# A change to a kernel

A Trainium2 kernel in raw Bass. Each change is traced through the code before it is run; then its result is given, and at the end why.

## The inputs

From the reference program:

~~~python
D_MODEL = 1024
BATCH = 1
SEQ = 256
DEPTH = 1
PLE_DIM = 256
EPS = 1e-6
GLA_HEADS = 4
GLA_DK = D_MODEL // 2 // GLA_HEADS
GLA_DV = D_MODEL // GLA_HEADS
GLA_RANK = 16
GLA_TAU = 16.0
GLA_CHUNK = 64
GLA_QK_W = GLA_HEADS * GLA_DK
GLA_V_W = GLA_HEADS * GLA_DV
ATT_GROUPS = ((128, 1), (512, 4), (2048, 16))
ATT_HEADS_PER_GROUP = 4
ATT_HEAD_DIM = 128
N_ATT_GROUPS = len(ATT_GROUPS)
N_ATT_HEADS = N_ATT_GROUPS * ATT_HEADS_PER_GROUP
ATT_W = ATT_HEADS_PER_GROUP * ATT_HEAD_DIM
ATT_BLOCK = 128
REL_BUCKETS = 32
REL_MAX_DIST = 2048
D_FF = 4 * D_MODEL
NEG_INF = -1e30
SPLIT_SIZES = (GLA_QK_W, GLA_QK_W, GLA_V_W, GLA_V_W, GLA_RANK,
               N_ATT_GROUPS * 3 * ATT_W, 2 * D_MODEL)
IN_COLS = sum(SPLIT_SIZES)
DEPTH_2 = 2
CHUNK = 64
N_MIXERS = 2
N_CONV_LAYERS = (DEPTH_2 + 1) // 2
N_MLA_LAYERS = DEPTH_2 // 2
D_FF_2 = 2816
FFN_RES_WEIGHT = 0.5
CONV_WIDTH = 31
N_HEADS = 8
QK_NOPE = 128
QK_ROPE = 64
V_HEAD = 128
Q_LORA = 512
KV_LORA = 256
Q_BLOCK = 128
def setup_inputs(seed=0):
    out = dict(first_inputs(seed))
    for name, value in second_inputs(seed + 1).items():
        if name != "x":
            out[name + "_2"] = value
    return out
def setup_inputs(seed=0):
    import zlib
    import numpy as np
    out = dict(_drawn_inputs(seed))
    spreads = {}
    factors = {'ln1': 3.483,
     'b_a': 3.555,
     'gla_gn': 7.559,
     'ln2': 3.054,
     'ln3': 54.508,
     'ffn_norm1_2': 5.117,
     'mix_norm_2': 4.343,
     'ffn_norm2_2': 5.973,
     'conv_norm_2': 4.15,
     'mla_q_norm_2': 8.0,
     'mla_kv_norm_2': 8.0,
     'final_norm_2': 8.084}
    for name, (base, spread) in spreads.items():
        noise = np.random.default_rng([zlib.crc32(name.encode()), seed]).standard_normal(out[name].shape)
        drawn = base * np.exp(spread * noise) if base else spread * noise
        out[name] = __import__('jax').numpy.asarray(drawn.astype(out[name].dtype))
    for name, factor in factors.items():
        out[name] = (out[name] * factor).astype(out[name].dtype)
    return out
~~~

## The kernel

This version passes the check below. Parts that the changes do not touch are left out, as marked.

~~~python
from contextlib import ExitStack
import numpy as np
import concourse.bass as bass
from concourse import mybir
F32 = mybir.dt.float32
F32R = mybir.dt.float32r
BF16 = mybir.dt.bfloat16
I32 = mybir.dt.int32
ACT = mybir.ActivationFunctionType
ALU = mybir.AluOpType
AX_X = mybir.AxisListType.X
P = 128
D = 1024
T = 256
NT = T // P
NC = D // P
EPS = 1e-6
W = 256
RING = 8
ROUND_AHEAD = 5
REST_AHEAD = 4
PLE = 256
GLA_H, GLA_DK, GLA_DV, GLA_RANK, GLA_CHUNK = 4, 128, 256, 16, 64
GLA_QK, GLA_V = GLA_H * GLA_DK, GLA_H * GLA_DV
ATT_GROUPS = ((128, 1), (512, 4), (2048, 16))
ATT_G, ATT_H, HD = 3, 4, 128
ATT_W = ATT_H * HD
REL_BUCKETS, REL_MAX_DIST = 32, 2048
NEG = -1e30
FF1, FF2 = 4 * D, 2816
CONV_W = 31
MLA_H, NOPE, ROPE, VH, Q_LORA, KV_LORA = 8, 128, 64, 128, 512, 256
MLA_CHUNK = 64
ROPE_THETA = 10000.0
BIAS_N = 384
SHIFTED = T + CONV_W - 1
COL_HA = 2 * GLA_QK + 2 * GLA_V
COL_ATT = COL_HA + GLA_RANK
COL_GATE = COL_ATT + ATT_G * 3 * ATT_W
GAINS = (("ln1", 8), ("ln2", 8), ("ln3", 8), ("gla_gn", 8), ("ln_f", 8), ("ffn_norm1_2", 16),
# ... lines 41 to 46 left out
GAIN_N = _n
COPIES = [(h, q) for h in range(4) for q in range(4)]
COPIES_ACT, COPIES_DVE, COPIES_POOL = COPIES[0:5], COPIES[5:12], COPIES[12:16]
SILENT = ("conv", "ffn1_up0", )
ATT_AT = {2: (64, 68, 72), 0: (32, 36, 44), 1: (40, 48, 56)}
GLA_AT = {("gla_k", 0): "z", ("gla_k", 1): "log", ("gla_v", 0): "cum", ("gla_v", 1): "q'", ("gla_v", 2): "kdec",
          ("gla_v", 3): "scores", ("att_q2", 0): "upd0", ("att_q2", 1): "upd2", ("att_k2", 0): "o",
          ("att_k2", 1): "on0", ("att_v2", 0): "on1", ("att_v2", 1): "oT", ("att_q0", 0): "og0", ("att_q0", 1): "og1"}
WIDE = (["gla_q", "gla_k", "gla_v", "mlp1", "mlp2"] + [f"att_{w}{g}" for w in "qkv" for g in range(3)]
# ... lines 56 to 70 left out
def rope_table():
    half = ROPE // 2
    freq = (ROPE_THETA ** (-2.0 * np.arange(half) / ROPE)).astype(np.float32)
    out = np.zeros((P, 1 + P), np.float32)
    for m in range(P):
        out[m, 0] = freq[m % half]
        if m % ROPE < half:
            out[m + half, 1 + m] = -1.0
        else:
            out[m - half, 1 + m] = 1.0
    return out
def lin(const, coeff, i):
    return const if i is None or coeff == 0 else i * coeff + const
class Phase:
    def __init__(self, name, src, groups, kns, moving, evac, layout="F", width=W, loop=None):
        self.name, self.src, self.groups, self.kns = name, src, groups, kns
        self.moving, self.evac, self.layout, self.width, self.loop = moving, evac, layout, width, loop
        self.k0 = [sum(kns[:j]) for j in range(len(kns))]
    def segments(self):
        if self.loop is None:
            yield list(range(self.groups)), None
            return
        first, per, turns = self.loop
        yield list(range(first)), None
        yield list(range(first, first + per)), turns
        yield list(range(first + per * turns, self.groups)), None
    def halves(self, g):
        return self.name in WIDE and (g < self.groups - 1 or self.evac[0] in ("keep", "keep_tok"))
    def block(self, g, j):
        return self.block0 + g * len(self.kns) + j
def program(nc, a, out):
    with ExitStack() as ctx:
        def sb(name, shape, dt=F32):
            return ctx.enter_context(nc.sbuf_tensor(name, shape, dt))
        def sem(name):
            return ctx.enter_context(nc.semaphore(name))
        guard = nc.sbuf_tensor("plain", [P, 64, T], F32)
# ... lines 108 to 110 left out
        raw_guard = nc.sbuf_tensor("raw", [P, RING, 4, 2, W], F32)
# ... lines 112 to 122 left out
        sq = sb("sq", [P, 2, 2, T])
        gained = sb("gained", [P, 2, T])
        acc = sb("acc", [P, 2, T])
# ... lines 126 to 158 left out
        bias_dram = nc.dram_tensor("bias_rows", (ATT_G, ATT_H, BIAS_N), F32, kind="Internal").ap()
        ps = ctx.enter_context(nc.psum_tensor("ps", [P, 2, 2, 512], F32))
        misc = ctx.enter_context(nc.psum_tensor("misc", [P, 4, 512], F32))
        misc_flat = misc[:, :, :].rearrange("p a b -> p (a b)")
        def units(u, n=1):
            return plain[:, u:u + n, :] if u < 64 else extra[:, u - 64:u - 64 + n, :]
        def unit(u):
            return units(u)[:, 0, :]
        def flat(u, n=1):
            return plain[:, u:u + n, :].rearrange("p a b -> p (a b)")
        def bcast(ap, n):
            return ap.unsqueeze(1).to_broadcast([P, n, ap.shape[-1]])
        relout = flat(56, 5)[0:ATT_H, 0:ATT_G * BIAS_N]
        def rows(ap):
            return ap.rearrange("(k p) n -> p k n", p=P)
        def cols(ap, at=0, width=W):
            v = rows(ap)
            return lambda g, k, n: [(0, width, v[:, k:k + n, bass.ds(g * width + at, width)])]
        def pair_cols(a1, a2):
            v = rows(a1), rows(a2)
            return lambda g, k, n: [(0, W, v[g[1]][:, k:k + n, bass.ds(g[0] * W, W)])]
        def wide(ap, at, n):
            v = rows(ap)
            return lambda g, k, m: [(0, n, v[:, k:k + m, at:at + n])]
        def lora(ap, first, size, per_head, heads):
            v = ap.rearrange("(k p) h d -> p k h d", p=P)
            return lambda g, k, n: [(h * size, size, v[:, k:k + n, g * heads + h, first:first + size])
                                    for h in range(heads)]
        w_in = a["w_in"][0]
# ... lines 188 to 190 left out
        def from_xa(k):
            return xa[:, k, :, :]
        def from_parts(c):
            return lambda k: parts[:, c + k, :, :]
        phases = []
        def add(*args, **kw):
            phases.append(Phase(*args, **kw))
# ... lines 198 to 217 left out
        def ffn(w, i, nxt):
            add(f"{w}_up{i}", pair_cols(a[f"{w}_w1_2"][i], a[f"{w}_w3_2"][i]), 2 * FF2 // W, K8, from_xa,
                ("swiglu",), loop=(2, 4, 4))
            if nxt is None:
                add(f"{w}_down{i}", cols(a[f"{w}_w2_2"][i]), 4, K22, from_parts(0), ("out",), layout="T")
            else:
                add(f"{w}_down{i}", cols(a[f"{w}_w2_2"][i]), 4, K22, from_parts(0), ("resid", 0.5, nxt))
# ... lines 225 to 246 left out
        GATES = {"func": 1, "swiglu": 0.5, "glu": 0.5}
# ... lines 248 to 266 left out
        after = {"w_out": "mlp1", "mlp2": "w_pg", "pw2": "ffn2_up0", "ffn1_down0": "pw1", "ffn2_down0": "ffn1_up1",
                 "ffn1_down1": "mla_a", "w_o": "ffn2_up1"}
        norms, pairs, new_x_at, sums, told = {}, {}, {}, 0, 0
# ... lines 270 to 276 left out
        pair_of = {"w_out": "mlp1", "mlp2": "w_pg", "w_pp": "ln_f", "ffn1_down0": "pw1", "pw2": "ffn2_up0",
                   "ffn2_down0": "ffn1_up1", "ffn1_down1": "mla_a", "w_o": "ffn2_up1"}
# ... lines 279 to 284 left out
        def shifted(i):
            return flat(13 + 9 * (i % 2), 9)[:, 0:8 * SHIFTED].rearrange("p (c q t) -> p c q t", c=2, q=4)
        def shift_copy(i, h, q):
            at = CONV_W - 1 - h
            return shifted(i)[32 * h:32 * h + 32, :, q, at:at + T], glu[32 * q:32 * q + 32, i % 2, :, :]
        def conv_w(c):
            return flat(44 + 4 * c if c < 5 else 31 + 4 * (c - 5), 4).rearrange("p (m q n) -> p m q n", m=8, q=4)
# ... lines 292 to 294 left out
        def bias_of(h, t):
            b = sbias[:, h % 2, :, :]
            return bass.AP(b.tensor, b.offset + (t + 1) * P - 1, [list(b.ap[0]), [T, ATT_G], [-1, (t + 1) * P]])
        def softmax_places(ng, par):
            n, par = ng * P, par % 3
            at = par * 3 * P
            return (logit[:, at:at + n], logit[:, at + n:at + 3 * n], probT[:, at:at + n],
                    probT[:, at + n:at + 3 * n], stat[:, 8 * par:8 * par + 6])
        def logit_banks(ng, par):
            if ng == 1:
                return misc[:, par % 2, 0:P], misc[:, par % 2, P:3 * P]
            return misc[:, 0, 0:ng * P], misc_flat[:, 512:512 + 2 * ng * P]
        def probT_banks(ng, par):
            if ng == 1:
                return misc[:, 2 + par % 2, 0:P], misc[:, 2 + par % 2, P:3 * P]
            return logit_banks(ng, par)
# ... lines 311 to 338 left out
        squared = sem("squared")
        summed = sem("summed")
        norm_sum = sem("norm_sum")
# ... lines 342 to 353 left out
        def name_steps(engine, names):
            for n in names:
                order[engine][n] = len(order[engine]) + 1
        def heads(*stages):
            return [f"mla{i - late}.{name}" for i in range(MLA_H + 4) for name, late in stages if 0 <= i - late < MLA_H]
# ... lines 359 to 373 left out
        def pe_did(e, n):
            e.wait_ge(s_pe, order["pe"][n])
        def dv_did(e, n):
            e.wait_ge(s_dv, order["dv"][n])
        def ac_did(e, n):
            e.wait_ge(s_ac, order["ac"][n])
        def locate(s):
            return blocks[s]
# ... lines 382 to 422 left out
        def _(pe):
            mm = nc.tensor.matmul
            def product_group(p, g, i, per, first):
# ... lines 426 to 429 left out
                for j, kn in enumerate(p.kns):
                    s = p.block(g, j)
                    slot = s % RING
                    pe.wait_ge(lo_done, lin(s + 1, RING if i is not None else 0, i))
                    for kk in range(kn):
                        k = p.k0[j] + kk
# ... lines 436 to 439 left out
                        for c in range(p.width // P):
                            o = ps[:, bank, c, :]
                            st, en = k == 0, k == nk - 1
                            F = p.layout == "F"
# ... lines 444 to 457 left out
            def conv_sum(early):
                q = pairs["conv"][0]
                if early:
                    pe.wait_ge(val_done, by["pw1"].group0 + 7)
                    pe.wait_ge(summed, q + 3)
                else:
                    pe.wait_ge(squared, q + 4)
                for c in range(2):
                    last = mm(conv_ss, ones[:, :], acc[:, c, :] if early else sq[:, (q + 3) % 2, c, :],
                              start=early and c == 0, stop=not early and c == 1, skip_group_check=True)
                if not early:
                    last.then_inc(norm_sum, 1)
            def norm_sum_step(name, width=2, token=False):
                q, n = pairs[name]
                pe.wait_ge(summed, q + n)
                if norms[name] >= 1:
                    pe.wait_ge(norm_root, norms[name])
                for c in range(2):
                    last = mm(misc[:, 3, 0:T], ones[:, :], acc[:, c, :], start=(c == 0), stop=(c == 1),
                              skip_group_check=True)
                if token:
                    for t in range(NT):
                        for c in range(2):
                            last = mm(misc[:, 3, T + t:T + t + 1], acc[:, c, t * P:(t + 1) * P], ones[:, 0:1],
                                      start=False, stop=(c == 1), skip_group_check=True)
                last.then_inc(norm_sum, 1)
            def transpose_to(dst, src, n=P):
                return nc.tensor.transpose(dst, src, ident[0:n, 0:n])
# ... lines 486 to 498 left out
            def relative_bias():
                pe.wait_ge(s_setup, 16 * 6)
                for g in range(ATT_G):
                    last = mm(misc[0:ATT_H, g, 0:BIAS_N],
                              relrow[:, g * ATT_H:(g + 1) * ATT_H], onehot[:, g * BIAS_N:(g + 1) * BIAS_N],
                              start=True, stop=True)
                last.then_inc(s_pe, 1)
# ... lines 506 to 603 left out
            def att_head(h, step):
                if step == "qk":
                    if h == 0:
                        pe.wait_ge(kept, by["att_v1"].kept0 + 2)
                        dv_did(pe, "og")
                if step == "pv" and h:
                    dv_did(pe, f"att{h - 1}.o")
                attend(f"att{h}", step, ATT_G, lambda g: [(unit(ATT_AT[g][0] + h), unit(ATT_AT[g][1] + h))],
                       lambda g, t: unit(ATT_AT[g][2] + 2 * (h // 2) + t)[:, (h % 2) * P:(h % 2) * P + P])
            def conv_pair(i):
                pe.wait_ge(copied_act, i + 1)
                pe.wait_ge(copied_dve, i + 1)
                pe.wait_ge(copied_pool, i + 1)
                pe.wait_ge(conv_w_ready, 5 if i < 2 else NC)
                for c in range(2):
                    for m in range(8):
                        for q in range(4):
                            last = mm(misc[32 * q:32 * q + 32, i, c * T:(c + 1) * T], conv_w(2 * i + c)[:, m, q, :],
                                      shifted(i)[:, c, q, 4 * m:4 * m + T], start=(m == 0), stop=(m == 7),
                                      skip_group_check=True)
                last.then_inc(s_pe, 1)
            def rope_turns():
                pe.wait_ge(kept, by["uq_rope"].kept0 + 2)
                for n in range(2):
                    for c in range(2):
                        last = mm(misc[:, n, c * T:(c + 1) * T], ropec[:, 1:1 + P], plain[:, 28 + 2 * n + c, :],
                                  start=(c == 0), stop=(c == 1), skip_group_check=True)
                    last.then_inc(s_pe, 1)
                mm(misc[:, 2, 0:T], ropec[:, 1:1 + P], plain[:, 6, :], start=True, stop=True).then_inc(s_pe, 1)
# ... lines 633 to 648 left out
            def tokens_of_x(t):
                if t == 0:
                    pe.wait_ge(new_x, new_x_at["ffn2_up1"] + 4)
                for k in range(NC):
                    last = transpose_to(misc_flat[:, t * D + k * P:t * D + (k + 1) * P], x[:, k, t * P:(t + 1) * P])
                last.then_inc(s_pe, 1)
# ... lines 655 to 712 left out
        def _(act):
            act_fn = nc.scalar.activation
            mine = [0]
            def step(ins):
                mine[0] += 1
                ins.then_inc(actq, 1)
                act.wait_ge(actq, mine[0])
            sides = [0]
            def settle():
                sides[0] += 1
                act.wait_ge(s_ac, sides[0])
            def round_block(p, g, j, s0, i):
                slot, kn = s0 % RING, p.kns[j]
                act.wait_ge(raw_landed[slot], lin(landed[s0], 16, i))
                nc.scalar.copy(wsplit[:, slot, 0:kn, 0, 0:p.width], raw[:, slot, 0:kn, 1, 0:p.width]
                               ).then_inc(hi_done, 1)
            def ahead(p, g, j, i):
                s = p.block(g, j) + ROUND_AHEAD
                if i is None:
                    if s < len(blocks):
                        round_block(*locate(s), s, None)
                else:
                    o = g * len(p.kns) + j + ROUND_AHEAD
                    round_block(p, o // len(p.kns), o % len(p.kns), s, i)
            def shift_copies(n):
                dv_did(act, f"glu{n}")
                act.wait_ge(pads_zero, 1)
                if n >= 2:
                    pe_did(act, f"conv{n - 2}")
                for h, q in COPIES_ACT:
                    last = nc.scalar.copy(*shift_copy(n, h, q))
                last.then_inc(copied_act, 1)
            def take_lohalf(p, g, i, per):
                G = p.group0 + g
                act.wait_ge(used, lin(p.block(g, len(p.kns) - 1) + 1, RING if i is not None else 0, i))
                if G >= 2:
                    act.wait_ge(val_done, lin(G - 1, per, i))
                nc.scalar.copy(lohalf[:, G % 2, :, :], ps[:, G % 2, :, T:2 * T]).then_inc(lohalf_done, 1)
            def square_pair(name, c, src):
# ... lines 752 to 756 left out
                if q >= 2:
                    act.wait_ge(summed, q - 1)
                if name == "ln_f":
                    for k in range(2):
                        last = act_fn(sq[:, q % 2, k, :], src[:, k, :], ACT.Square,
                                      scale=gain_sq[:, 2 * c + k:2 * c + k + 1])
                    last.then_inc(squared, 1)
                else:
                    act_fn(sq[:, q % 2, :, :], src, ACT.Square).then_inc(squared, 1)
            def norm_step(name, features=D, token=False):
                n = norms[name]
                act.wait_ge(norm_sum, n + 1)
                if n >= 1:
                    act.wait_ge(norm_read, n)
                last = act_fn(root[:, :], conv_ss if name == "conv" else misc[:, 3, 0:T], ACT.Sqrt, bias=consts[:, 2:3] if name == "ln_f" else consts[:, 0:1], scale=1.0 / features)
                if token:
                    last = act_fn(root_tok[:, :], misc[:, 3, T:T + NT], ACT.Sqrt, bias=consts[:, 0:1],
                                  scale=1.0 / features)
                last.then_inc(norm_root, 1)
# ... lines 776 to 862 left out
            def angles():
                dv_did(act, "trig")
                act_fn(sin[:, :], gained[:, 0, :], ACT.Sin, scale=0.5)
                act_fn(cos[:, :], gained[:, 1, :], ACT.Sin, scale=-0.5, bias=consts[:, 1:2]).then_inc(s_ac, 1)
                settle()
            for p in phases:
                for groups, turns in p.segments():
# ... lines 870 to 876 left out
                    for g in groups:
# ... lines 878 to 889 left out
                        if p.name == "ffn1_up0" and g == 18:
                            norm_step("ffn1_up0")
                        if p.name == "gates" and g % 2 == 1:
                            attend(f"att{g // 2}", ATT_G, "exp")
                        if (p.name == "gates" and g % 2 == 0 and g) or (p.name == "y_gla" and g == 0):
                            attend(f"att{g // 2 - 1 if g else 3}", ATT_G, "pT")
                        if p.name == "pw1" and g in (2, 4, 6):
# ... lines 897 to 902 left out
                        if p.name == "mla_a" and g == 2:
                            norm_step("cq", Q_LORA)
                        if p.name == "ukv_v" and g < 3:
                            attend(f"mla{g}", 1, "exp", g)
                        if p.name == "ffn1_up0" and g < 2:
                            for c in (2 * g, 2 * g + 1):
                                square_pair("ffn1_up0", c, x[:, 2 * c:2 * c + 2, :])
                        if p.name == "pw1" and g in (4, 6):
                            square_pair("conv", g // 2 - 2, misc[:, g // 2 - 2, :].rearrange("p (k t) -> p k t", k=2))
                if p.name == "pw1":
                    shift_copies(3)
                    for c in (2, 3):
                        square_pair("conv", c, misc[:, c, :].rearrange("p (k t) -> p k t", k=2))
                    norm_step("conv")
                    for i in range(4):
                        dv_did(act, f"convn{i}")
# ... lines 919 to 923 left out
                if p.name == "mla_kr":
                    norm_step("ckv", KV_LORA, token=True)
                if p.name == "ukv_v":
                    for i in range(2, MLA_H + 2):
# ... lines 928 to 937 left out
        def _(v):
            vec = nc.vector
            TT, TS, STT = vec.tensor_tensor, vec.tensor_scalar, vec.scalar_tensor_tensor
            mine = [0]
            loop = [None, 0]
            halves = [0, 0]
            def step(ins):
                mine[0] += 1
                ins.then_inc(dve, 1)
                v.wait_ge(dve, lin(mine[0], loop[1], loop[0]))
            def done(name, ins):
                ins.then_inc(s_dv, 1)
                v.wait_ge(s_dv, order["dv"][name])
            def keep(p, g, ins):
                ins.then_inc(kept, 1)
                v.wait_ge(kept, p.kept0 + g + 1)
            def rest_block(p, g, j, s0, i):
                slot, kn = s0 % RING, p.kns[j]
                v.wait_ge(hi_done, lin(s0 + 1, RING, i))
                TT(wsplit[:, slot, 0:kn, 1, 0:p.width], raw[:, slot, 0:kn, 1, 0:p.width],
                   wsplit[:, slot, 0:kn, 0, 0:p.width].bitcast(F32), ALU.subtract).then_inc(lo_done, 1)
            def ahead(p, g, j, i):
                s = p.block(g, j) + REST_AHEAD
                if i is None:
                    if s < len(blocks):
                        rest_block(*locate(s), s, None)
                else:
                    o = g * len(p.kns) + j + REST_AHEAD
                    rest_block(p, o // len(p.kns), o % len(p.kns), s, i)
            def split_gained(dst, src, at, n, gain=gain):
                after_split()
                for c in range(n):
                    ins = TS(gained[:, c, :], src[:, c, :], gain[:, at + c:at + c + 1], None, ALU.mult)
                step(ins)
                split(dst, gained[:, :, :], n)
            def after_split():
                if halves[0]:
                    v.wait_ge(ready, lin(halves[0], halves[1], loop[0]))
            def split(dst, src, n):
                step(vec.tensor_copy(dst[:, :, 0, :], src))
                TT(dst[:, :, 1, :], src, dst[:, :, 0, :].bitcast(F32), ALU.subtract).then_inc(ready, n)
                halves[0] += n
            def norm_step(name, dst=rstd, token=False):
                v.wait_ge(norm_root, norms[name] + 1)
                if token:
                    step(vec.reciprocal(rstd_tok[:, :], root_tok[:, :]))
                vec.reciprocal(dst[:, :], root[:, :]).then_inc(norm_read, 1)
                v.wait_ge(norm_read, norms[name] + 1)
            def evacuate(p, g, i, per):
                kind, nch, G = p.evac[0], p.width // P, p.group0 + g
                r2 = bcast(rstd[:, :], nch)
                total = ps[:, G % 2, 0:nch, 0:T]
                def taken():
                    if not p.halves(g):
                        v.sem_inc(val_done, 1)
                if p.halves(g):
# ... lines 994 to 996 left out
                    v.wait_ge(val_done, lin(G + 1, per, i))
                    total = val[:, :, :]
                else:
                    v.wait_ge(used, lin(p.block(g, len(p.kns) - 1) + 1, RING if i is not None else 0, i))
                    after_split()
                if kind == "ha":
                    keep(p, g, TT(ha[0:GLA_RANK, :], total[0:GLA_RANK, 0, :], rstd[0:GLA_RANK, :], ALU.mult))
                    taken()
                if kind == "keep":
                    r = rstd2 if p.name in ("ukv_nope",) else rstd
                    scale = p.evac[2] if len(p.evac) > 2 else 1.0
                    keep(p, g, STT(units(p.evac[1] + 2 * g, nch), total, scale, bcast(r[:, :], nch),
                                   ALU.mult, ALU.mult))
                    taken()
                if kind == "keep_sq":
                    name, c = ("cq" if g < 2 else "ckv"), g % 2
                    TT(units(2 * g, 2), total, r2, ALU.mult).then_inc(new_x, 1)
                    v.wait_ge(new_x, new_x_at[name] + c + 1)
                    taken()
                    split_gained(parts[:, 4 + 2 * g:6 + 2 * g, :, :], units(2 * g, 2),
                                 GAIN_AT["mla_q_norm_2"] + 2 * g if g < 2 else GAIN_AT["mla_kv_norm_2"], 2)
                if kind == "keep_tok":
                    for t in range(NT):
                        ins = TS(unit(p.evac[1] + 2 * g + t), total[:, t, :], rstd_tok[:, t:t + 1], None, ALU.mult)
                    keep(p, g, ins)
                    taken()
                if kind == "func":
                    n = p.gate0 + g
                    if n >= 1:
                        v.wait_ge(gate_out, n)
                    TT(t1[:, :, :], total, r2, ALU.mult).then_inc(gate_in, 1)
                    v.wait_ge(gate_in, n + 1)
                    taken()
                if kind in ("swiglu", "glu") and g % 2 == 0:
                    n = p.gate0 + g // 2
                    v.wait_ge(gate_out, lin(n, per // 2, i))
                    TT(t1[:, :, :], total, r2, ALU.mult).then_inc(gate_in, 1)
                    v.wait_ge(gate_in, lin(n + 1, per // 2, i))
                    taken()
                if kind in ("swiglu", "glu") and g % 2 == 1:
                    n, c = p.gate0 + g // 2, lin(g - 1, per, i)
                    if kind == "glu":
                        step(TT(t2[:, :, :], total, r2, ALU.mult))
                        taken()
                    v.wait_ge(gate_out, lin(n + 1, per // 2, i))
                    if kind == "glu":
                        n = g // 2
                        if n >= 2:
# ... lines 1045 to 1048 left out
                        if n >= 2:
                            pe_did(v, f"conv{n - 2}")
                        for h, q in COPIES_DVE:
                            ins = vec.tensor_copy(*shift_copy(n, h, q))
                        ins.then_inc(copied_dve, 1)
                    else:
                        step(TT(t2[:, :, :], total, gated[:, :, :], ALU.mult))
                        taken()
                        split(parts[:, bass.ds(c, 2), :, :], t2[:, :, :], 2)
                if kind == "relu2":
                    c = lin(2 * g, 2 * per, i)
                    if p.halves(g):
# ... lines 1061 to 1065 left out
                    split(parts[:, bass.ds(c, 2), :, :], t2[:, :, :], 2)
                if kind == "times":
                    v.wait_ge(gate_out, by["gates"].gate0 + 8)
                    u = p.evac[1] + 2 * g
                    step(TT(units(u, 2), total, units(u, 2), ALU.mult))
                    taken()
                if kind == "mix":
                    u, w = p.evac[1] + 2 * g, p.evac[2] + 2 * g
                    step(TT(t2[:, :, :], total, units(w, 2), ALU.mult))
                    taken()
                    step(TT(t2[:, :, :], t2[:, :, :], units(u, 2), ALU.add))
                    c = (8 if g < 2 else 24) + 2 * g
                    split(parts[:, c:c + 2, :, :], t2[:, :, :], 2)
                if kind == "out":
                    if g == 0:
                        ac_did(v, "xtok1")
                        step(TS(half_tok[:, :], rstd_tok[:, :], 0.5, None, ALU.mult))
                    at = slice(g * W, (g + 1) * W)
                    for t in range(NT):
                        STT(x_tok[:, t, at], total[:, t, :], half_tok[:, t:t + 1], x_tok[:, t, at], ALU.mult, ALU.add
                            ).then_inc(new_tok, 1)
                    v.wait_ge(new_tok, 2 * g + 2)
                    taken()
                    if g == 0:
                        v.wait_ge(s_gain_row, 16)
                    step(TT(out_tok[:, :, at], x_tok[:, :, at], bcast(gain_row[:, at], NT), ALU.mult))
                if kind == "resid":
                    xs = x[:, 2 * g:2 * g + 2, :]
                    if p.name == "mlp2" or "_down" in p.name:
                        if g == 0 and p.name == "mlp2":
                            step(TT(rstd[:, :], rstd[:, :], rstd[:, :], ALU.mult))
                        step(TT(val[:, :, :], total, r2, ALU.mult))
                        taken()
                        STT(xs, val[:, :, :], p.evac[1], xs, ALU.mult, ALU.add).then_inc(new_x, 1)
                        v.wait_ge(new_x, new_x_at[pair_of[p.name]] + g + 1)
                    else:
                        STT(xs, total, p.evac[1], xs, ALU.mult, ALU.add).then_inc(new_x, 1)
                        v.wait_ge(new_x, new_x_at[pair_of[p.name]] + g + 1)
                        taken()
                    if p.evac[2] is not None:
                        split_gained(xa[:, 2 * g:2 * g + 2, :, :], xs, p.evac[2] + 2 * g, 2)
                if kind == "ple":
                    v.wait_ge(gate_out, by["w_pg"].gate0 + 4)
                    xs = x[:, 2 * g:2 * g + 2, :]
                    step(TT(t2[:, :, :], total, units(2 * g, 2), ALU.mult))
                    taken()
                    TT(xs, xs, t2[:, :, :], ALU.add).then_inc(new_x, 1)
                    v.wait_ge(new_x, new_x_at[pair_of[p.name]] + g + 1)
                    split_gained(xa[:, 2 * g:2 * g + 2, :, :], xs, 2 * g, 2, gain_both)
            def scale_residual(c):
                at = GAIN_AT["ln_f"] + 2 * c
                for k in range(2):
                    ins = STT(x[:, 2 * c + k, :], x[:, 2 * c + k, :], gain[:, at + k:at + k + 1], rstd2[:, :],
                              ALU.mult, ALU.mult)
                done(f"lnf{c}", ins)
            def gla_step(k):
                b3 = flat(36, 4).rearrange("p (h c t) -> p h c t", h=GLA_H, c=4)
                if k == "z":
                    pe_did(v, "z")
                    done("z", vec.tensor_copy(flat(24, 4), misc_flat[:, 0:1024]))
                    done("abs", STT(flat(28, 4), flat(24, 4), -1.0, flat(24, 4), ALU.mult, ALU.max))
                if k == "log":
                    ac_did(v, "log")
                    done("log", STT(flat(32, 4), flat(24, 4), 0.0, flat(28, 4), ALU.min, ALU.subtract))
                if k == "cum":
                    pe_did(v, "cum")
                    done("b", vec.tensor_copy(flat(36, 4), misc_flat[:, 0:1024]))
                    bl = b3[:, :, :, GLA_CHUNK - 1:GLA_CHUNK].rearrange("p h c t -> p (h c t)")
                    step(vec.tensor_copy(blast[:, :], bl))
                    done("blast", TT(flat(48, 4).rearrange("p (n t) -> p n t", n=16),
                                     blast[:, :].unsqueeze(2).to_broadcast([P, 16, GLA_CHUNK]),
# ... lines 1137 to 1141 left out
                if k == "kdec":
                    done("gla_in", TT(flat(4, 4), flat(4, 4), flat(48, 4), ALU.mult))
                    step(vec.memset(flat(44, 4), 0.0))
                if k == "scores":
                    pe_did(v, "scores")
                    done("attn", vec.copy_predicated(
                        flat(44, 4).rearrange("p (n t) -> p n t", n=8), bcast(tri[:, :].bitcast(I32), 8),
                        misc_flat[:, 0:1024].rearrange("p (n t) -> p n t", n=8)))
                if k == "upd0":
                    pe_did(v, "upd0")
                    v.wait_ge(s_rel, 16)
                    done("st0", vec.tensor_copy(flat(52, 4), misc_flat[:, 0:1024]))
                if k == "upd2":
                    for n in (1, 2):
# ... lines 1156 to 1162 left out
                if k in ("on0", "on1"):
                    t = int(k[2])
                    if t == 0:
                        ac_did(v, "oroot")
                        step(vec.reciprocal(stat[:, 16:24], stat[:, 8:16]))
                    for h in range(GLA_H):
                        n = 4 * t + h
# ... lines 1170 to 1183 left out
            def attend(name, ng, what, dst=None, par=0):
                l0, l1, _, _, st = softmax_places(ng, par)
                if what == "max":
                    pe_did(v, f"{name}.qk")
                    o0, o1 = logit_banks(ng, par)
                    def three(ap):
                        return ap.rearrange("p (g j) -> p g j", g=ng)
                    if ng > 1:
# ... lines 1192 to 1195 left out
                        o0, o1 = l0, l1
                    vec.tensor_reduce(st[:, 0:1], o0, AX_X, ALU.max)
                    step(vec.tensor_reduce(st[:, 1:2], o1, AX_X, ALU.max))
                    done(f"{name}.max", TS(st[:, 2:4], st[:, 0:2], -1.0, None, ALU.mult))
                if what == "norm":
                    ac_did(v, f"{name}.exp")
                    step(vec.reciprocal(st[:, 0:2], st[:, 4:6]))
                    TS(l0, l0, st[:, 0:1], None, ALU.mult)
                    done(f"{name}.norm", TS(l1, l1, st[:, 1:2], None, ALU.mult))
                if what == "o":
                    pe_did(v, f"{name}.pv")
                    done(f"{name}.o", vec.tensor_copy(dst, misc[:, 3, 0:T]))
            def head_out(h):
                pe_did(v, f"mla{h}.pv")
                split(parts[:, h:h + 1, :, :], ps[:, 0, h % 2:h % 2 + 1, 0:T], 1)
# ... lines 1211 to 1225 left out
            pe_did(v, "gainT")
            done("gain", vec.tensor_copy(gain[:, :], ps[:, 0, 0, 0:GAIN_N]))
            for c in range(4):
                v.wait_ge(new_x, c + 1)
# ... lines 1230 to 1236 left out
            def relative_bias():
                pe_did(v, "rel")
                for g in range(ATT_G):
                    ins = vec.tensor_copy(relout[:, g * BIAS_N:(g + 1) * BIAS_N], misc[0:ATT_H, g, 0:BIAS_N])
                done("rel", ins)
            def angles():
                ang, turn = val[:, 0, :], val[:, 1, :]
                v.wait_ge(s_setup, 16 * 6)
                step(vec.tensor_copy(ang, posi))
                step(TS(ang, ang, ropec[:, 0:1], None, ALU.mult))
                step(TS(turn, ang, 1.0 / TWO_PI, MAGIC, ALU.mult, ALU.add))
                step(TS(turn, turn, MAGIC, None, ALU.subtract))
                step(STT(ang, turn, -PI_A, ang, ALU.mult, ALU.add))
                step(STT(ang, turn, -PI_B, ang, ALU.mult, ALU.add))
                step(STT(gained[:, 0, :], turn, -PI_C, ang, ALU.mult, ALU.add))
                done("trig", STT(gained[:, 1, :], gained[:, 0, :], -1.0, gained[:, 0, :], ALU.mult, ALU.max))
            def sine_and_cosine():
                ang, turn = val[:, 0, :], val[:, 1, :]
                ac_did(v, "trig")
                step(STT(turn, sin[:, :], 2.0, cos[:, :], ALU.mult, ALU.mult))
                step(TT(ang, sin[:, :], sin[:, :], ALU.mult))
                step(TS(cos[:, :], ang, -2.0, 1.0, ALU.mult, ALU.add))
                done("setup", vec.tensor_copy(sin[:, :], turn))
            for p in phases:
                if p.name == "y_gla":
# ... lines 1262 to 1265 left out
                for groups, turns in p.segments():
                    if turns is not None:
                        base, split0 = mine[0], halves[0]
                        halves[1] = {"relu2": 8, "swiglu": 4}[p.evac[0]]
                        per_turn = {"relu2": 2 * 4, "swiglu": 2 * 2}[p.evac[0]]
                        with v.Fori(0, turns) as i:
                            loop[:] = [i, per_turn]
                            for g in groups:
                                for j in range(len(p.kns)):
                                    ahead(p, g, j, i)
                                evacuate(p, g, i, len(groups))
                        assert mine[0] - base == per_turn, (mine[0] - base, per_turn)
                        mine[0] = base + per_turn * turns
                        assert halves[0] - split0 == halves[1]
                        halves[:] = [split0 + halves[1] * turns, 0]
                        loop[:] = [None, 0]
                        continue
                    for g in groups:
                        for j in range(len(p.kns)):
                            ahead(p, g, j, None)
                        if g == 0 and p.name in norm_at:
                            norm_step(norm_at[p.name], token=p.name in ("ha", "ffn2_up1"))
                        if p.name == "w_pg" and g == 0:
                            lnf, f1 = GAIN_AT["ln_f"], GAIN_AT["ffn_norm1_2"]
                            TT(gain_both[:, :], gain[:, lnf:lnf + NC], gain[:, f1:f1 + NC], ALU.mult)
                            done("lnf_gain", TT(gain_sq[:, :], gain[:, lnf:lnf + NC], gain[:, lnf:lnf + NC], ALU.mult))
                        if p.name == "ffn1_up0" and g >= 18:
                            if g == 18:
                                norm_step("ffn1_up0", rstd2)
                            scale_residual(g - 18)
                        if p.name == "w_pg" and g == 2:
                            pe_did(v, "pT")
                            done("ple_free", vec.tensor_copy(units(44, 2), misc[:, 0, :].rearrange(
                                "p (k t) -> p k t", k=2)))
                            split(parts[:, 16:18, :, :], units(44, 2), 2)
                        if p.name == "w_pg" and g == 3:
                            pe_did(v, "tapsT")
                            done("taps", vec.tensor_copy(taps[:, :], misc[:, 1, 0:2 * P]))
                        if p.name == "gates" and g % 2 == 1:
                            attend(f"att{g // 2}", ATT_G, "max")
                            attend(f"att{g // 2}", ATT_G, "norm")
                        if p.name == "ukv_v":
                            if g < 3:
                                attend(f"mla{g}", 1, "max", par=g)
                            if 1 <= g < 3:
                                attend(f"mla{g - 1}", 1, "norm", par=g - 1)
                        evacuate(p, g, None, 0)
                        if p.name == "ukv_nope" and g == 1:
# ... lines 1314 to 1320 left out
                        if p.name == "att_v2" and g == 0:
                            sine_and_cosine()
                        if (p.name == "gates" and g % 2 == 0 and g) or (p.name == "y_gla" and g == 0):
                            h = g // 2 - 1 if g else 3
                            attend(f"att{h}", ATT_G, "o", plain[:, 60 + h, :])
                            if h == 3:
                                split(parts[:, 24:28, :, :], units(60, 4), 4)
                if p.name == "pw1":
                    norm_step("conv")
                    for i in range(5):
                        if i < 4:
                            done(f"convn{i}", TT(units(2 * i, 2), misc[:, i, :].rearrange("p (k t) -> p k t", k=2),
                                                 bcast(rstd[:, :], 2), ALU.mult))
                        if i:
                            ac_did(v, f"conv{i - 1}")
                            split(parts[:, 14 + 2 * i:16 + 2 * i, :, :], units(2 * i - 2, 2), 2)
                if p.name == "mla_kr":
                    norm_step("cq")
                    norm_step("ckv", rstd2, token=True)
                if p.name == "ukv_v":
                    for i in range(3, MLA_H + 4):
# ... lines 1342 to 1347 left out
            v.wait_ge(squared_tok, 8)
            done("outsum", vec.tensor_reduce(half_tok[:, :], sum_tok[:, :, :], AX_X, ALU.add))
            ac_did(v, "outroot")
            done("out", vec.reciprocal(rstd_tok[:, :], root_tok[:, :]))
            for h in range(2):
                part = out_tok[:, 0, h * D // 2:(h + 1) * D // 2]
                TS(part, part, rstd_tok[:, 0:1], None, ALU.mult).then_inc(scaled_dve, 1)
        @block.gpsimd
        def _(pl):
            gp = nc.gpsimd
            mine = [0]
            def step(ins):
                mine[0] += 1
                ins.then_inc(pool, 1)
                pl.wait_ge(pool, mine[0])
# ... lines 1363 to 1387 left out
            def shift_copies(n):
                dv_did(pl, f"glu{n}")
                if n >= 2:
                    pe_did(pl, f"conv{n - 2}")
                for h, q in COPIES_POOL:
                    last = gp.tensor_copy(*shift_copy(n, h, q))
                last.then_inc(copied_pool, 1)
                pl.wait_ge(copied_pool, n + 1)
            def conv_weights(c):
                tq = taps[:, c // 4 * P:(c // 4 + 1) * P].rearrange("p (m g) -> p m g", m=8)
                tq = tq[:, :, 4 * (c % 4):4 * (c % 4) + 4].unsqueeze(3).to_broadcast([P, 8, 4, 32])
                gp.tensor_tensor(conv_w(c), quad[:, :].unsqueeze(1).unsqueeze(1).to_broadcast([P, 8, 4, 32]), tq,
                                 ALU.mult).then_inc(conv_w_ready, 1)
            for name, (q0, n) in pairs.items():
# ... lines 1402 to 1413 left out
                if name == "w_pg":
# ... lines 1415 to 1417 left out
                    for h in range(2):
                        for m in range(8):
                            nt = min(4, CONV_W - 4 * m)
                            pl.dma_start(dw_rows[16 * m:16 * m + 16, h * P:h * P + 32 * nt].rearrange(
                                "g (j c) -> g j c", j=nt), dw[h, :, 4 * m:4 * m + nt, :]).then_inc(s_dw, 16)
                if name == "pw1":
                    dv_did(pl, "taps")
                    for c in range(5):
                        conv_weights(c)
                if name == "conv":
                    pl.wait_ge(used, by["pw1"].block0)
                    for i in range(2):
                        gp.memset(shifted(i)[:, :, :, 0:CONV_W - 1], 0.0)
                        last = gp.memset(shifted(i)[:, :, :, SHIFTED - 3:SHIFTED], 0.0)
                    last.then_inc(pads_zero, 1)
                    pl.wait_ge(pads_zero, 1)
                    shift_copies(0)
                    for c in range(5, NC):
                        conv_weights(c)
                    pl.wait_ge(conv_w_ready, NC)
                    shift_copies(1)
                if name == "ln_f":
                    pl.wait_ge(used, by["w_pg"].block0)
                    pl.dma_start(plain[:, 40:42, :], a["p"][0, 0].rearrange("(t p) n -> p t n", p=P)
                                 ).then_inc(s_p, 16)
                if norms[name] >= 1:
                    pl.wait_ge(norm_sum, norms[name])
                for c in range(n):
                    q = q0 + c
                    pl.wait_ge(squared, q + 1)
                    if name == "conv" and c == 3:
                        pl.wait_ge(norm_sum, norms[name] + 1)
                        pl.sem_inc(summed, 1)
                    elif c == 0:
                        gp.tensor_copy(acc[:, :, :], sq[:, q % 2, :, :]).then_inc(summed, 1)
                    else:
                        pl.wait_ge(summed, q)
                        gp.tensor_tensor(acc[:, :, :], acc[:, :, :], sq[:, q % 2, :, :], ALU.add).then_inc(summed, 1)
                    if name == "conv" and c < 2:
                        pl.wait_ge(summed, q + 1)
                        shift_copies(c + 2)
TWO_PI = 6.283185307179586
MAGIC = 12582912.0
PI_A = 6.28125
PI_B = float(np.float32(round((TWO_PI - PI_A) * 2 ** 18) / 2 ** 18))
PI_C = float(np.float32(TWO_PI - PI_A - PI_B))
_INS = ["x", "p", "ln1", "w_in", "w_a2", "b_a", "gla_gn", "w_o_gla", "w_o_attn", "w_out", "ln2", "w_mlp1", "w_mlp2",
        "ln3", "w_pp", "w_pg", "rel_bias", "ln_f", "positions_2", "ffn_norm1_2", "ffn1_w1_2", "ffn1_w3_2",
        "ffn1_w2_2", "mix_norm_2", "ffn_norm2_2", "ffn2_w1_2", "ffn2_w3_2", "ffn2_w2_2", "conv_w_pw1_2",
        "conv_w_dw_2", "conv_norm_2", "conv_w_pw2_2", "mla_w_a_2", "mla_q_norm_2", "mla_kv_norm_2", "mla_w_uq_2",
        "mla_w_ukv_2", "mla_w_o_2", "final_norm_2"]
def kernel(**inputs):
# ... lines 1470 to 1478 left out
    for name, arr in given.items():
        arrays[f"in_{name}_dram"] = arr
        args[name] = nc.dram_tensor(f"in_{name}_dram", arr.shape, _mybir.dt.from_np(arr.dtype),
                                    kind="ExternalInput").ap()
    out = nc.dram_tensor("out_0_dram", (1, T, D), _mybir.dt.float32, kind="ExternalOutput").ap()
    program(nc, args, out)
# ... lines 1485 to 1487 left out
~~~

## The check

Each version is built for the chip and then run in the instruction-level simulator with its race detector on. The run must end, and the outputs must be finite and agree with the reference within bounds. A version can fail by a data race, a semaphore race, a deadlock, NaN or inf, wrong values, a read of memory that it has not written, or a refusal by the build. The simulator fills memory that was never written with NaN and refuses most reads of bytes that still belong to an earlier tile.

## Change 1, to the kernel above

~~~diff
--- before.py
+++ after.py
@@ -1015,6 +1015,8 @@
                     taken()
                     split_gained(parts[:, 4 + 2 * g:6 + 2 * g, :, :], units(2 * g, 2),
                                  GAIN_AT["mla_q_norm_2"] + 2 * g if g < 2 else GAIN_AT["mla_kv_norm_2"], 2)
+                    if g:
+                        add_squares("cq" if g < 2 else "ckv", 2 if g < 2 else 1)
                 if kind == "keep_tok":
                     for t in range(NT):
                         ins = TS(unit(p.evac[1] + 2 * g + t), total[:, t, :], rstd_tok[:, t:t + 1], None, ALU.mult)
@@ -1089,6 +1091,8 @@
                     if g == 0:
                         v.wait_ge(s_gain_row, 16)
                     step(TT(out_tok[:, :, at], x_tok[:, :, at], bcast(gain_row[:, at], NT), ALU.mult))
+                if kind == "resid" and g >= 2:
+                    add_squares(pair_of[p.name], g)
                 if kind == "resid":
                     xs = x[:, 2 * g:2 * g + 2, :]
                     if p.name == "mlp2" or "_down" in p.name:
@@ -1104,7 +1108,11 @@
                         taken()
                     if p.evac[2] is not None:
                         split_gained(xa[:, 2 * g:2 * g + 2, :, :], xs, p.evac[2] + 2 * g, 2)
+                    if g == 3:
+                        add_squares(pair_of[p.name], 4)
                 if kind == "ple":
+                    if g >= 2:
+                        add_squares("ln_f", g)
                     v.wait_ge(gate_out, by["w_pg"].gate0 + 4)
                     xs = x[:, 2 * g:2 * g + 2, :]
                     step(TT(t2[:, :, :], total, units(2 * g, 2), ALU.mult))
@@ -1112,6 +1120,23 @@
                     TT(xs, xs, t2[:, :, :], ALU.add).then_inc(new_x, 1)
                     v.wait_ge(new_x, new_x_at[pair_of[p.name]] + g + 1)
                     split_gained(xa[:, 2 * g:2 * g + 2, :, :], xs, 2 * g, 2, gain_both)
+                    if g == 3:
+                        add_squares("ln_f", 4)
+            def add_squares(name, c):
+                q, n = pairs[name]
+                if c == n:
+                    v.wait_ge(squared, q + n)
+                if c == 2 or c == n == 1:
+                    v.wait_ge(norm_sum, norms[name])
+                    v.wait_ge(squared, q + min(n, 2))
+                if c == n == 1:
+                    vec.tensor_copy(acc[:, :, :], sq[:, q % 2, :, :]).then_inc(summed, 1)
+                elif c == 2:
+                    TT(acc[:, :, :], sq[:, q % 2, :, :], sq[:, (q + 1) % 2, :, :], ALU.add).then_inc(summed, 2)
+                elif c > 2:
+                    v.wait_ge(squared, q + c)
+                    v.wait_ge(summed, q + c - 1)
+                    TT(acc[:, :, :], acc[:, :, :], sq[:, (q + c - 1) % 2, :, :], ALU.add).then_inc(summed, 1)
             def scale_residual(c):
                 at = GAIN_AT["ln_f"] + 2 * c
                 for k in range(2):
@@ -1289,6 +1314,8 @@
                             lnf, f1 = GAIN_AT["ln_f"], GAIN_AT["ffn_norm1_2"]
                             TT(gain_both[:, :], gain[:, lnf:lnf + NC], gain[:, f1:f1 + NC], ALU.mult)
                             done("lnf_gain", TT(gain_sq[:, :], gain[:, lnf:lnf + NC], gain[:, lnf:lnf + NC], ALU.mult))
+                        if p.name == "ffn1_up0" and 1 <= g < 4:
+                            add_squares("ffn1_up0", g + 1)
                         if p.name == "ffn1_up0" and g >= 18:
                             if g == 18:
                                 norm_step("ffn1_up0", rstd2)
@@ -1442,6 +1469,8 @@
                                  ).then_inc(s_p, 16)
                 if norms[name] >= 1:
                     pl.wait_ge(norm_sum, norms[name])
+                if name not in ("w_in", "conv"):
+                    continue
                 for c in range(n):
                     q = q0 + c
                     pl.wait_ge(squared, q + 1)
~~~

### Trace

1. The diff, hunk by hunk.
 - Hunk 1, `keep_sq`: for g=1 and g=2, calls `add_squares` for "cq" (2) or "ckv" (1).
 - Hunk 2, `resid`: for g>=2, calls it with c=g before the evacuation of x.
 - Hunk 3, `resid`: adds a call with c=4 after g=3. At the top of `ple`, g>=2 calls it for "ln_f".
 - Hunk 4, `ple`: a c=4 call at g=3. It also defines `add_squares` on VectorE, which touches `acc`, `sq`, and waits on `squared`, `norm_sum`, `summed`.
 - Hunk 5: in the phase walk, `if p.name == "ffn1_up0" and 1 <= g < 4`, a call with c=g+1.
 - Hunk 6: GpSimd skips its sum for every name but "w_in" and "conv".

2. Operand legality and arithmetic. `TT(acc, sq[q % 2], sq[(q + 1) % 2], ALU.add)` has SBUF operands, each [P,2,T] F32, all starting at partition 0. With n=4: c=2 adds 2 to `summed`, c=3 adds 1, c=4 adds 1, which totals 4. With n=2 (cq) the single c=2 call adds 2. With n=1 (ckv) the copy adds 1. So the count matches `pe.wait_ge(summed, q + n)` when every call is made.

3. Is `acc` overwritten while TensorE still reads it? The c=2 and c=n=1 forms wait `norm_sum >= norms[name]`. That increment sits on the last matmul of the previous norm, so it fires on completion. The c>2 forms wait `summed >= q+c-1`, which covers VectorE's own preceding write, as the Trainium skill (VectorE, DRAIN section) demands for a same-engine read-after-write. No overlap there.

4. Does the `sq` ring still hold? ScalarE waits `summed >= q-1` before pair q. Pairs q0 and q0+1 fill both slots without the current norm's sum. Pair q0+2 waits for q0+1, which the +2 supplies, and pair q0+3 waits for q0+2, supplied by the same increment, after both slots have been read. The ring is respected.

5. Handover between GpSimd and VectorE on `summed` around "conv". GpSimd's last one is `pl.sem_inc(summed, 1)` after norm_sum >= norms["conv"]+1. VectorE's first for ffn2_up0 waits the same norm_sum value, so could the two increments race? With conv at q0=C, VectorE also waits `squared >= C+6`. Pair C+5 is squared only after ScalarE saw `summed >= C+4`, and that requires the sem_inc. The chain through ScalarE orders them. In the other direction, GpSimd's first conv sum waits for pw1's norm_sum, which follows all pw1 increments. No semaphore race.

6. GpSimd runs further ahead now. In "pw1" it still waits `dv_did(pl, "taps")` and, from the previous iteration, the ln_f norm sum before writing units 44 to 63. In "conv" it waits `used >= by["pw1"].block0` before the pads, and "glu0" before the copies. The printed lines show no remaining reader of those units in that window; parts of the aliasing (lines 108 to 122) are left out.

7. The resid and ple calls, walked. Group 2 calls c=2, needing pairs 0 and 1, whose `new_x` came from groups 0 and 1. Group 3 calls c=3, needing pair 2. After group 3's `new_x`, c=4 needs pair 3. The phases are `w_out`, `mlp2`, `pw2`, `w_o`, the downs mapped to a norm, and `w_pp`; the printed downs have four groups and no loop. All four sums are issued, so each norm completes. Where ScalarE squares them is left out (evacuate and square_pair partly omitted).

8. The keep_sq calls: g=1 gives cq c=2, g=2 gives ckv c=1. The latter waits for cq's norm sum on TensorE, whose `summed` was supplied at g=1. ScalarE's `norm_step("cq", Q_LORA)` at mla_a g=2 shows that sum is expected around there. VectorE has already split blocks up to four ahead. No cycle is visible.

9. The ffn1_up0 call. Here the groups matter. `ffn` creates `{w}_up{i}` with `2 * FF2 // W` = 5632/256 = 22 groups and `loop=(2, 4, 4)`. `segments()` yields:
 - [0, 1] with turns None,
 - [2, 3, 4, 5] with turns 4,
 - [18, 19, 20, 21] with turns None.

10. Which branch holds the new line? It sits beside `if p.name == "w_pg" and g == 0:` and `if p.name == "ffn1_up0" and g >= 18:`, in the second `for g in groups`. The `turns is not None` branch runs only `ahead(p, g, j, i)` and `evacuate(p, g, i, len(groups))` inside `v.Fori`, then `continue`. So at which g does `1 <= g < 4` hold outside the loop?
 - g=0: false.
 - g=1: true, `add_squares("ffn1_up0", 2)`.
 - g=2, 3: only in the loop branch, which never reaches the line.
 - g=18 to 21: false.
 Calls with c=3 and c=4 are therefore never emitted.

11. Could another call supply them? Inside `evacuate`, ffn1_up0 has kind "swiglu", which has no printed `add_squares`. `pair_of` has no value "ffn1_up0", and `ple` names only "ln_f". GpSimd skips it by `if name not in ("w_in", "conv"): continue`. Nothing printed adds the missing 2.

12. Values. Let ffn1_up0 start at q0. ScalarE squares c=0,1 in g=0 and c=2,3 in g=1; these finish, since `summed` reaches q0+2. So `squared` reaches q0+4 while `summed` stops at q0+2. TensorE's `norm_sum_step("ffn1_up0")` waits `summed >= q0+4`; n is set in a left-out line, but ScalarE's four squares fix it at 4. ScalarE's `norm_step("ffn1_up0")` at g=18 waits for that norm_sum, and VectorE's at g=18 waits `norm_root`. TensorE waits for `summed`, whose only later suppliers are VectorE calls from ffn1_down0 on, behind VectorE's g=18 wait, or GpSimd's conv sums, behind later norm_sums. GpSimd itself waits in "pw1" for norm_sum >= norms["pw1"], the same missing increment. The wait is closed on itself.

13. Weighing. The earlier norms (mlp1, w_pg, ln_f) are complete and ordered, so nothing seems to fail before ffn1_up0. There the two sums assigned to groups 2 and 3 are lost because those groups exist only inside the hardware loop. This holds on every schedule: TensorE, ScalarE, VectorE and GpSimd should all stop around group 18. The forecast is a deadlock.

Verdict before the run: it deadlocks (chance of passing: 3 in 100).

### Result

The version deadlocked.

~~~text
DeadlockException: Deadlock detected!
simulate(): machine quiescent with 8 timeline(s) still parked — deadlock:
  Core 0: PL waits for PE, PE waits for PL.
  The program has branches, so an instruction said to be still to come may never run.
  Core 0: PL is stuck at I-15559 (EventSemaphore, just before kernel.py:1457): norm_sum (Sem138) is 4 and must be >= 5. PE I-5326 (Matmult, kernel.py:476) would add 1, but comes 2 instructions after I-5324, where PE is stuck; 8 more instructions would add to it.
  Core 0: PE is stuck at I-5324 (EventSemaphore, just before kernel.py:476): summed (Sem137) is 18 and must be >= 20. PL I-15583 (TensorCopy, kernel.py:1481) would add 1, but comes 19 instructions after I-15559, where PL is stuck; 20 more instructions would add to it.
  Core 0: ACT is stuck at I-11061 (EventSemaphore, just before kernel.py:771): norm_sum (Sem138) is 4 and must be >= 5. PE I-5326 (Matmult, kernel.py:476) would add 1, but comes 2 instructions after I-5324, where PE is stuck; 8 more instructions would add to it.
  Core 0: DVE is stuck at I-13599 (Reciprocal, kernel.py:984): norm_root (Sem139) is 4 and must be >= 5. ACT I-11062 (Activation, kernel.py:771) would add 1, but comes 2 instructions after I-11061, where ACT is stuck; 8 more instructions would add to it.
  Core 0: SP is stuck at I-536 (DMACopy, kernel.py:400): used (Sem129) is 212 and must be >= 213. PE I-5344 (Matmult, kernel.py:451) would add 1, but comes 19 instructions after I-5324, where PE is stuck; 247 more instructions would 
~~~

## Trying a fix

Step 10 found it: the calls for groups 2 and 3 fall inside the hardware loop. Hence `summed` is 18 and PE needs 20; PL and ACT lack `norm_sum` 5, DVE `norm_root` 5. Steps 7 and 8 find no lost call elsewhere. The repair owes both additions before `norm_step("ffn1_up0", rstd2)`, which DVE already reaches.

~~~diff
--- before.py
+++ after.py
@@ -1315,8 +1315,10 @@
                             TT(gain_both[:, :], gain[:, lnf:lnf + NC], gain[:, f1:f1 + NC], ALU.mult)
                             done("lnf_gain", TT(gain_sq[:, :], gain[:, lnf:lnf + NC], gain[:, lnf:lnf + NC], ALU.mult))
-                        if p.name == "ffn1_up0" and 1 <= g < 4:
-                            add_squares("ffn1_up0", g + 1)
+                        if p.name == "ffn1_up0" and g == 1:
+                            add_squares("ffn1_up0", 2)
                         if p.name == "ffn1_up0" and g >= 18:
                             if g == 18:
+                                add_squares("ffn1_up0", 3)
+                                add_squares("ffn1_up0", 4)
                                 norm_step("ffn1_up0", rstd2)
                             scale_residual(g - 18)
~~~

The call at group 1 frees both `sq` slots, so ScalarE can square pairs 2 and 3. The two calls at group 18 raise `summed` from 18 to 20 before VectorE waits for `norm_root`. Later squares still wait on `summed`, so the slots stay intact meanwhile. The remaining risk is a later fault hidden by this stop, such as the cq and ckv handover, whose TensorE positions and ScalarE squares are left out. That leaves a pass likely. Chance of passing: 82 in 100.

The patched version passed the check.

The pass confirms that the missing two additions were the fault, and that no hidden fault, the cq and ckv handover included, shows in the simulator; the patched version was not run on a chip. The patch cures the fault: VectorE now sums all four pairs of `ffn1_up0`. It gives up adding pairs 2 and 3 early, since both additions now wait for group 18, just before the norm needs them.

## Why change 1 failed

Each `pe.wait_ge(summed, q + n)` needs n increments that are really emitted; this follows from the code and the message. Before the change, GpSimd's `for c in range(n)` supplied all four, outside VectorE's `v.Fori` and its `continue`. A chip would hang as well (not run), since the Trainium skill on debugging hangs lists unsatisfiable semaphore waits as a cause.

The trace in hindsight. The forecast was right. Step 10 decided it, and step 12 carried it to the stopped count: with q0=16 the message prints exactly the predicted 18 against 20. Step 12's n=4, inferred with its setting line left out, is confirmed by the 20, and the GpSimd wait it named is printed as well. Steps 6, 7 and 8 leaned on left-out lines (aliasing, where ScalarE squares, where the cq sum is issued). The deadlock settles none of them for later phases; the patched version has the same calls there, and its pass covers them in the simulator only.

To carry over. When per-group work is placed in a phase that is split into unrolled groups and a hardware loop, list the groups that really reach the new line, and check that the increments they emit equal what the semaphore's waiter needs.
